# A change to a kernel

A Trainium2 kernel in raw Bass for eight cores. Each change is traced through the code before it is run; then its result is given, and at the end why.

## The reference

~~~python
import jax, jax.numpy as jnp
from jax import lax
import numpy as np
D_MODEL = 1024
BATCH = 2
SEQ = 8192
DEPTH = 1
MLA_HEADS = 8
MLA_Q_LORA = 256
MLA_KV_LORA = 128
MLA_NOPE_DIM = 64
MLA_ROPE_DIM = 32
MLA_V_DIM = 64
FOX_HEADS = 8
FOX_HEAD_DIM = 64
D_FF = 4 * D_MODEL
Q_BLOCK = 128
ROPE_THETA = 10000.0
NORM_EPS = 1e-6
MAX_POS_OFFSET = 1024
FORGET_BIAS_LO = 1.0
FORGET_BIAS_HI = 6.0
IN_SPLITS = (MLA_Q_LORA, MLA_KV_LORA, MLA_ROPE_DIM,
             FOX_HEADS * FOX_HEAD_DIM, FOX_HEADS * FOX_HEAD_DIM, FOX_HEADS * FOX_HEAD_DIM,
             FOX_HEADS, D_MODEL, D_MODEL)
D_IN = sum(IN_SPLITS)
FORGET_COL_START = sum(IN_SPLITS[:6])
kernel_name = "hybrid_mla_fox_gated_block"
def rms_norm(x, g):
    xf = x.astype(jnp.float32)
    y = xf * lax.rsqrt(jnp.mean(xf * xf, axis=-1, keepdims=True) + NORM_EPS)
    return (y * g.astype(jnp.float32)).astype(x.dtype)
def rope(x, positions):
    half = x.shape[-1] // 2
    inv_freq = ROPE_THETA ** (-jnp.arange(half, dtype=jnp.float32) / half)
    ang = positions.astype(jnp.float32)[:, None, :, None] * inv_freq
    cos, sin = jnp.cos(ang), jnp.sin(ang)
    xf = x.astype(jnp.float32)
    x1, x2 = xf[..., :half], xf[..., half:]
    out = jnp.concatenate([x1 * cos - x2 * sin, x2 * cos + x1 * sin], axis=-1)
    return out.astype(x.dtype)
def causal_block_attention(q, k, v, scale, log_f_cum=None):
    B, H, S, _ = q.shape
    dv = v.shape[-1]
    n_blocks = S // Q_BLOCK
    kf = k.astype(jnp.float32)
    vf = v.astype(jnp.float32)
    k_pos = jnp.arange(S)
    def one_block(i):
        start = i * Q_BLOCK
        qb = lax.dynamic_slice_in_dim(q, start, Q_BLOCK, axis=2).astype(jnp.float32)
        s = jnp.einsum('bhqd,bhkd->bhqk', qb, kf) * scale
        if log_f_cum is not None:
            fq = lax.dynamic_slice_in_dim(log_f_cum, start, Q_BLOCK, axis=2)
            s = s + fq[..., :, None] - log_f_cum[..., None, :]
        q_pos = start + jnp.arange(Q_BLOCK)
        mask = k_pos[None, :] <= q_pos[:, None]
        s = jnp.where(mask, s, -jnp.inf)
        p = jax.nn.softmax(s, axis=-1)
        return jnp.einsum('bhqk,bhkd->bhqd', p, vf)
    out = lax.map(one_block, jnp.arange(n_blocks))
    out = jnp.moveaxis(out, 0, 2).reshape(B, H, S, dv)
    return out.astype(v.dtype)
def split_heads(t, n_heads):
    B, S, _ = t.shape
    return t.reshape(B, S, n_heads, -1).transpose(0, 2, 1, 3)
def merge_heads(t):
    B, H, S, d = t.shape
    return t.transpose(0, 2, 1, 3).reshape(B, S, H * d)
def setup_inputs(seed: int = 0) -> dict:
    key = jax.random.key(seed)
    ks = jax.random.split(key, 20)
    L = DEPTH
    def w(k, shape, fan_in):
        return jax.random.normal(k, shape, jnp.float32) * fan_in ** -0.5
    def gain(k, shape):
        return 1.0 + 0.05 * jax.random.normal(k, shape, jnp.float32)
    x = jax.random.normal(ks[0], (BATCH, SEQ, D_MODEL), jnp.float32)
    offset = jax.random.randint(ks[1], (BATCH, 1), 0, MAX_POS_OFFSET, dtype=jnp.int32)
    positions = (offset + jnp.arange(SEQ, dtype=jnp.int32)[None, :]).astype(jnp.int32)
    b_in = 0.02 * jax.random.normal(ks[2], (L, D_IN), jnp.float32)
    forget_bias = jnp.linspace(FORGET_BIAS_LO, FORGET_BIAS_HI, FOX_HEADS, dtype=jnp.float32)
    b_in = b_in.at[:, FORGET_COL_START:FORGET_COL_START + FOX_HEADS].add(forget_bias)
    return {
        "x": x,
        "positions": positions,
        "ln_pre_mix": gain(ks[3], (L, D_MODEL)),
        "ln_post_mix": gain(ks[4], (L, D_MODEL)),
        "ln_pre_mlp": gain(ks[5], (L, D_MODEL)),
        "ln_post_mlp": gain(ks[6], (L, D_MODEL)),
        "w_in": w(ks[7], (L, D_MODEL, D_IN), D_MODEL),
        "b_in": b_in,
        "q_a_norm": gain(ks[8], (L, MLA_Q_LORA)),
        "w_uq": w(ks[9], (L, MLA_Q_LORA, MLA_HEADS * (MLA_NOPE_DIM + MLA_ROPE_DIM)), MLA_Q_LORA),
        "kv_a_norm": gain(ks[10], (L, MLA_KV_LORA)),
        "w_uk": w(ks[11], (L, MLA_KV_LORA, MLA_HEADS * MLA_NOPE_DIM), MLA_KV_LORA),
        "w_uv": w(ks[12], (L, MLA_KV_LORA, MLA_HEADS * MLA_V_DIM), MLA_KV_LORA),
        "w_o_mla": w(ks[13], (L, MLA_HEADS * MLA_V_DIM, D_MODEL), MLA_HEADS * MLA_V_DIM),
        "w_o_fox": w(ks[14], (L, FOX_HEADS * FOX_HEAD_DIM, D_MODEL), FOX_HEADS * FOX_HEAD_DIM),
        "w_out": w(ks[15], (L, D_MODEL, D_MODEL), D_MODEL),
        "w_ff1": w(ks[16], (L, D_MODEL, D_FF), D_MODEL),
        "w_ff2": w(ks[17], (L, D_FF, D_MODEL), D_FF),
    }
def reference(x, positions, ln_pre_mix, ln_post_mix, ln_pre_mlp, ln_post_mlp,
              w_in, b_in, q_a_norm, w_uq, kv_a_norm, w_uk, w_uv,
              w_o_mla, w_o_fox, w_out, w_ff1, w_ff2):
    split_idx = [int(v) for v in np.cumsum(IN_SPLITS)[:-1]]
    for l in range(DEPTH):
        h = rms_norm(x, ln_pre_mix[l])
        z = jnp.einsum('bsd,de->bse', h, w_in[l]) + b_in[l]
        (c_q, c_kv, k_r, fq, fk, fv, f_logit, ga_logit, gb_logit) = jnp.split(z, split_idx, axis=-1)
        c_q = rms_norm(c_q, q_a_norm[l])
        q_full = split_heads(jnp.einsum('bsr,re->bse', c_q, w_uq[l]), MLA_HEADS)
        q_nope, q_rot = q_full[..., :MLA_NOPE_DIM], q_full[..., MLA_NOPE_DIM:]
        q_rot = rope(q_rot, positions)
        c_kv = rms_norm(c_kv, kv_a_norm[l])
        k_nope = split_heads(jnp.einsum('bsr,re->bse', c_kv, w_uk[l]), MLA_HEADS)
        v_mla = split_heads(jnp.einsum('bsr,re->bse', c_kv, w_uv[l]), MLA_HEADS)
        k_rot = rope(k_r[:, None, :, :], positions)
        B, H, S, _ = k_nope.shape
        q_mla = jnp.concatenate([q_nope, q_rot], axis=-1)
        k_mla = jnp.concatenate([k_nope, jnp.broadcast_to(k_rot, (B, H, S, MLA_ROPE_DIM))], axis=-1)
        o_mla = causal_block_attention(q_mla, k_mla, v_mla, (MLA_NOPE_DIM + MLA_ROPE_DIM) ** -0.5)
        y_mla = jnp.einsum('bse,ed->bsd', merge_heads(o_mla), w_o_mla[l])
        q_fox = split_heads(fq, FOX_HEADS)
        k_fox = split_heads(fk, FOX_HEADS)
        v_fox = split_heads(fv, FOX_HEADS)
        log_f = jax.nn.log_sigmoid(f_logit.astype(jnp.float32))
        log_f_cum = jnp.cumsum(log_f, axis=1).transpose(0, 2, 1)
        o_fox = causal_block_attention(q_fox, k_fox, v_fox, FOX_HEAD_DIM ** -0.5, log_f_cum)
        y_fox = jnp.einsum('bse,ed->bsd', merge_heads(o_fox), w_o_fox[l])
        merged = jax.nn.sigmoid(ga_logit) * y_mla + jax.nn.sigmoid(gb_logit) * y_fox
        mix_out = jnp.einsum('bsd,de->bse', merged, w_out[l])
        x = x + rms_norm(mix_out, ln_post_mix[l])
        h2 = rms_norm(x, ln_pre_mlp[l])
        u = jnp.einsum('bsd,df->bsf', h2, w_ff1[l])
        m = jnp.einsum('bsf,fd->bsd', jnp.square(jax.nn.relu(u)), w_ff2[l])
        x = x + rms_norm(m, ln_post_mlp[l])
    return x
~~~

## The kernel

This version passes the check below. Parts that the changes do not touch are left out, as marked.

~~~python
import contextlib
import itertools
import types
import numpy as np
import ml_dtypes
import concourse.bass as bass
import concourse.mybir as mybir
from concourse.bass_utils import run_bass_kernel_spmd
F32 = mybir.dt.float32
BF16 = mybir.dt.bfloat16
I32 = mybir.dt.int32
AF = mybir.ActivationFunctionType
ALU = mybir.AluOpType
S = 8192
# ... lines 15 to 21 stand in the diff
ACT_SHARE = (0.7, 0.4, 0.2, 0.1)
PI = float(np.pi)
C_CQ, C_CKV, C_KR, C_FQ, C_FK, C_FV, C_F, C_GA, C_GB = 0, 256, 384, 416, 928, 1440, 1952, 1960, 2984
class Tok:
    __slots__ = ("writers", "readers", "gen_deps")
    def __init__(self, after=()):
        self.writers = list(after)
        self.readers = []
        self.gen_deps = list(after)
def _snap(f):
    if f.__closure__ is None:
        return f
    cells = []
    for c in f.__closure__:
        try:
            cells.append(types.CellType(c.cell_contents))
        except ValueError:
            cells.append(c)
    return types.FunctionType(f.__code__, f.__globals__, f.__name__, f.__defaults__, tuple(cells))
_DEF_N = {"pe": 512, "act": 512, "dve": 512, "pool": 1024, "sp": 512}
WINDOW = 700
LAT = 170.0
DMA_RATE = 230.0
DMA_FIX = 1900.0
class _Cap:
    def dma_start(self, out=None, in_=None, **kw):
        return max(out.nbytes(), in_.nbytes())
def _cost(eng, dma, n):
    if dma:
        return 560.0 if eng == "pool" else 320.0
    if n is None:
        n = _DEF_N[eng]
    if eng == "pe":
        return max(n, 64) / 2.4 + 3.0
    if eng == "act":
        return n / 1.2 + 100.0
    if eng == "dve":
        return n / 0.96 + 90.0
    if eng == "pool":
        return n / 0.46 + 150.0
    return 50.0
class Ins:
    __slots__ = ("eng", "fn", "idx", "deps", "sig", "signo", "dma", "dsem", "dval", "dprev", "cost", "seg", "bar", "nosig", "nb")
    def __init__(self, eng, fn, dma):
        self.eng = eng
        self.fn = fn
        self.dma = dma
        self.cost = 0.0
        self.seg = 0
        self.bar = False
        self.nosig = False
        self.nb = 0
        self.deps = []
        self.sig = False
        self.signo = 0
        self.dsem = None
        self.dval = 0
        self.dprev = None
class Prog:
    ENGS = ("pe", "act", "dve", "pool", "sp")
    NRING = 12
    def __init__(self):
        self.ins = []
        self.last = {e: None for e in self.ENGS}
        self.dmas_since_barrier = []
        self.seg = 0
    def _add(self, eng, fn, reads, writes, dma, cow=(), track=True, n=None):
        i = Ins(eng, _snap(fn), dma)
        i.idx = len(self.ins)
        i.cost = _cost(eng, dma, n)
        i.seg = self.seg
        i.nosig = not track
        deps = {}
        for t in reads:
            for w in t.writers:
                deps[w.idx] = w
        for t in writes:
            g = list(t.writers) + list(t.readers)
            for w in g:
                deps[w.idx] = w
# ... lines 102 to 117 left out
        if dma:
            i.nb = i.fn(_Cap())
# ... lines 120 to 123 left out
    def op(self, eng, fn, reads=(), writes=(), cow=(), track=True, n=None):
        return self._add(eng, fn, reads, writes, False, cow, track, n)
    def dma(self, q, fn, reads=(), writes=(), cow=()):
        return self._add(q, fn, reads, writes, True, cow)
    def reschedule(self, segs):
# ... lines 129 to 138 left out
        for k, i in enumerate(new):
            i.idx = k
    def _list_schedule(self, lst):
        bars = [i for i in lst if i.bar]
        ops = [i for i in lst if not i.bar]
        pos = {id(i): k for k, i in enumerate(ops)}
        users = [[] for _ in ops]
        indeg = [0] * len(ops)
        for k, i in enumerate(ops):
# ... lines 148 to 156 left out
        for k, i in enumerate(ops):
# ... lines 158 to 168 left out
        while remaining:
# ... lines 170 to 175 left out
            for e in stale:
# ... lines 177 to 180 left out
                for k in ready[e]:
                    if k >= lim:
                        continue
                    st = depready[k]
                    if ops[k].dma and hl > st:
                        st = hl
                    if st < ef:
                        st = ef
                    if cand is None or (st, k) < cand:
                        cand = (st, k)
# ... lines 191 to 197 left out
            st, k = pick
# ... lines 199 to 202 left out
            if i.dma:
                eng_free[e] = st + i.cost
                pipe = max(pipe, st + i.cost) + i.nb / DMA_RATE
                f = pipe + DMA_FIX
                dma_hist[e].append(f)
            else:
                f = st + i.cost
# ... lines 210 to 233 left out
        self.sim_fin = {id(i): fin[k] for k, i in enumerate(ops)}
# ... lines 235 to 321 left out
def build_program(dbg=False):
    nc = bass.Bass("TRN2", target_bir_lowering=False)
    P = Prog()
# ... lines 325 to 333 left out
    mask_h = din("maskT", [128, 64], BF16)
# ... lines 335 to 381 left out
    def bcast_rows(h, off, n):
        return bass.AP(h, off, [[0, 128], [1, n]])
    def colvec(h, off, nchunks, p=128):
        return bass.AP(h, off, [[1, p], [p, nchunks]])
    def mk_alloc(es, side="left"):
        def sb(name, shape, dt):
            return es.enter_context(nc.sbuf_tensor(name, list(shape), dt, side=side))
        return sb
    with contextlib.ExitStack() as es0:
# ... lines 391 to 395 left out
        ident = sb0("ident", [128, 128], BF16)
# ... lines 397 to 399 left out
        t_ident, t_identf, t_cst = [Tok() for _ in range(3)]
        gain_hs = [g_pre_mix_h, g_post_mix_h, g_pre_mlp_h, g_post_mlp_h]
        def load_gains(sbx, name, idxs, after=()):
            gt = sbx(name, [128, len(idxs), D], F32)
            tk = Tok(after)
            for k, gi in enumerate(idxs):
# ... lines 406 to 411 left out
        P.op("dve", lambda e: e.tensor_copy(out=ident[:], in_=identf[:]), [t_identf], [t_ident])
# ... lines 413 to 433 left out
        def normA(x_ap, x_tok, g_ap, g_tok, xn_t, ring):
            st, st_tok = new_stat()
            xk, xtok = ring.next()
            P.op("act", lambda e: e.activation(out=xn_t[:, xk, :], in_=x_ap, func=AF.Square, accum_out=st[:, 0:1]), [x_tok], [st_tok, xtok], n=1024)
            rstd_from_ss(st[:, 0:1], D, [st_tok], st[:, 2:4], st_tok)
            P.op("dve", lambda e: e.scalar_tensor_tensor(out=xn_t[:, xk, :], in0=x_ap, scalar=st[:, 2:3], in1=g_ap,
# ... lines 440 to 444 left out
        SP = [esPS.enter_context(nc.psum_tensor(f"sp{k}", [128, 1024], F32)) for k in range(2)]
# ... lines 446 to 453 left out
        y_all = y_own + [ybank(SP[k], 512 * h_, sp_toks[k][h_]) for k in range(2) for h_ in range(2)] + [ybank(OA[k], 0, oa_toks[k]) for k in range(2)]
# ... lines 455 to 457 left out
            return yb["list"][yb["i"] % len(yb["list"])]
        def normB(xn_t, xk, xtok, dst_ap, dst_tok):
            _, pb, ptok = ynext()
            for fc in range(8):
                P.op("pe", lambda e: e.transpose(out=pb[:, fc * 128:(fc + 1) * 128], in_=xn_t[:, xk, fc * 128:(fc + 1) * 128],
                                                identity=ident[:]), [xtok, t_ident], [ptok], n=128)
            evac_copy(dst_ap, pb.rearrange("p (c t) -> p c t", c=8), [ptok], [dst_tok], n=1024)
        NKV = 3
        NVV = 2
        NQ = 4
        KT = sbX("KT", [96, NKV, 2048], BF16)
        VV = sbX("VV", [128, NVV, 2080], BF16)
        QQ = sbX("QQ", [96, NQ, 512], BF16)
        k_toks = [Tok() for _ in range(NKV)]
        v_toks = [Tok() for _ in range(NVV)]
        q_toks = [Tok() for _ in range(NQ)]
        maskT = sbX("maskTs", [128, 64], BF16)
        t_mask = Tok()
        P.dma("sp", lambda e: e.dma_start(out=maskT[:], in_=mask_h.ap()), [], [t_mask])
        NPT = 4
        PT = sbX("PT", [128, NPT, 1024], BF16)
        PT_ring = Ring(NPT)
        osb = sbX("osb", [65, 2, 512], F32)
        osb_ring = Ring(2)
        def piece_groups(j, q):
            if q < j:
                banks = [[(b, 0, 512, False)] for b in range(16 * q, 16 * q + 16)]
            else:
                base = 16 * j
                banks = [[(base, 0, 512, True)]]
                for w in range(1, 8):
                    banks.append([(base + 16 - w, 512 - 32 * w, 32 * w, True), (base + w, 32 * w, 512 - 32 * w, True)])
                banks.append([(base + 8, 256, 256, True)])
            return [banks[i:i + 2] for i in range(0, len(banks), 2)]
        pieces = [(j, pr, q, a) for j in range(4) for pr in range(8) for q in range(j + 1) for a in range(2)]
        piece_no = {pc: k for k, pc in enumerate(pieces)}
        loaded = [0, 0]
        def q_slot(j, pr, a):
            return (2 * (j * 8 + pr) + a) % NQ
        def load_piece(k):
            j, pr, q, a = pieces[k]
            mixer, h = pr // 4, 2 * (pr % 4) + a
            s_ = k % NKV
            cols = slice(q * 2048, (q + 1) * 2048)
            if q == 0:
                qc = slice(j * 512, (j + 1) * 512)
                qs = q_slot(j, pr, a)
                if mixer == 0:
                    P.dma("sp", lambda e: e.dma_start(out=QQ[0:96, qs, :], in_=QTm[h, :, qc]), [t_Qm[j]], [q_toks[qs]])
                else:
                    P.dma("sp", lambda e: e.dma_start(out=QQ[0:64, qs, :], in_=QTf[h * 64:(h + 1) * 64, qc]), [t_Qf[j]], [q_toks[qs]])
                    P.dma("sp", lambda e: e.dma_start(out=QQ[64:70, qs, :], in_=bass.AP(QFX, h * NOWN + j * 512, [[8 * NOWN, 6], [1, 512]])), [t_Qx[j]], [], [q_toks[qs]])
            Km, tKm, Kx, tKx, dx = (KTm, t_Km, KR[:, cols], t_KR, 96) if mixer == 0 else (KTf, t_Kf, bass.AP(KFX, h * S + q * 2048, [[8 * S, 6], [1, 2048]]), t_Kx, 70)
            P.dma("sp", lambda e: e.dma_start(out=KT[0:64, s_, :], in_=Km[h * 64:(h + 1) * 64, cols]), [tKm[q]], [k_toks[s_]])
            P.dma("sp", lambda e: e.dma_start(out=KT[64:dx, s_, :], in_=Kx), [tKx[q]], [], [k_toks[s_]])
            if a == 0:
                vs = (k // 2) % NVV
                Vs, tV = (Vm, t_Vm) if mixer == 0 else (Vf, t_Vf)
                P.dma("sp", lambda e: e.dma_start(out=VV[:, vs, :], in_=Vs[pr % 4, :, q * 2080:(q + 1) * 2080]), [tV[q]], [v_toks[vs]])
        def loads_upto(k, lim):
            while loaded[0] <= k and loaded[0] < lim:
                load_piece(loaded[0])
                loaded[0] += 1
        LAG = 2
        infl = []
        sp_i = [-1]
        piece_lim = [0]
        def qk_exp(j, pr, q, a, grp, first, last):
            mixer = pr // 4
            dk = 96 if mixer == 0 else 70
            scale = float(96 ** -0.5) if mixer == 0 else 0.125
            qs = q_slot(j, pr, a)
            pn = piece_no[(j, pr, q, a)]
            ks = pn % NKV
            sp_i[0] += 1
            sp = sp_i[0] % 2
            st = sp_toks[sp]
            loads_upto(pn, len(pieces))
            tot = 0
            for bi, bank in enumerate(grp):
# ... lines 538 to 554 stand in the diff
            mixer, h = pr // 4, 2 * (pr % 4) + a
            u = mixer * 8 + h
            otok = oa_toks[a]
            pn = piece_no[(j, pr, q, a)]
            vs = (pn // 2) % NVV
            for bi, bank in enumerate(grp):
                off = bi * 512
                for ki, (kb, c0, N, win) in enumerate(bank):
                    st_ = first and bi == ki == 0
                    sp_ = last and bi == len(grp) - 1 and ki == len(bank) - 1
                    vo = ((kb % 16) * 2 + a) * 65
                    P.op("pe", lambda e: e.matmul(OA[a][0:65, c0:c0 + N], lhsT=VV[:, vs, vo:vo + 65], rhs=PT[:, pt_, off:off + N],
                                                  start=st_, stop=sp_), [pttok, v_toks[vs]], [otok], n=N)
                    off += N
            loads_upto(pn + NKV - 1, piece_lim[0])
            if last:
                sk, stok = osb_ring.next()
                P.op("dve", lambda e: e.tensor_copy(out=osb[:, sk, :], in_=OA[a][0:65, :]), [otok], [stok])
                P.dma("sp", lambda e: e.dma_start(out=OT[mixer, h * 64:(h + 1) * 64, j * 512:(j + 1) * 512], in_=osb[0:64, sk, :]), [stok], [], [t_OT[j]])
                P.dma("sp", lambda e: e.dma_start(out=DEN.ap()[j, u:u + 1, :], in_=osb[64:65, sk, :]), [stok], [], [t_DEN[j]])
        def x_steps(j):
            out = []
            for pr in range(8):
                for q in range(j + 1):
                    groups = piece_groups(j, q)
                    for a in range(2):
                        for gi, grp in enumerate(groups):
                            cols = sum(b[2] for bank in grp for b in bank)
                            def step(pr=pr, q=q, a=a, grp=grp, first=(q == 0 and gi == 0), last=(q == j and gi == len(groups) - 1)):
                                qk_exp(j, pr, q, a, grp, first, last)
                                if len(infl) > LAG:
                                    pv()
                            out.append((2 * cols / 2.4, step))
            return out
        def x_flush():
            while infl:
                pv()
        def merge(xs, ys, delay=0.0, end=0.97, after_y=None):
            tx, ty = sum(c for c, _ in xs), sum(c for c, _ in ys)
            i = k = 0
            dx, dy = 0.0, 0.0
            while i < len(xs) or k < len(ys):
                if k == len(ys) and after_y is not None:
                    after_y()
                    after_y = None
                fx = 2.0 if i >= len(xs) else (dx - delay * tx) / ((end - delay) * tx)
                fy = 3.0 if k >= len(ys) else dy / ty
                if fy <= fx:
                    dy += ys[k][0]
                    ys[k][1]()
                    k += 1
                else:
                    dx += xs[i][0]
                    xs[i][1]()
                    i += 1
        esY = contextlib.ExitStack()
        sbY = mk_alloc(esY)
        XS = 4
        xt = sbY("xt", [128, XS, D], F32)
        xt_ring = Ring(XS)
        xn = sbY("xn", [128, 2, D], BF16)
        xn_ring = Ring(2)
        hT = sbY("hT", [128, 2, 8, 512], BF16)
        hT_toks = [[Tok() for _ in range(4)] for _ in range(2)]
        gbcA, t_gbcA = load_gains(sbY, "gbcA", [0])
        hTo = sbY("hTo", [128, 8, 512], BF16)
        t_hTo = Tok()
        tilesA, normed = {}, {}
        def sA_load(p, t):
            r0 = p * 512
            k, tk = xt_ring.next()
            P.dma("sp", lambda e: e.dma_start(out=xt[:, k, :], in_=xb[r0 + t * 128:r0 + (t + 1) * 128, :]), [], [tk])
            tilesA[(p, t)] = (k, tk)
        def sA_normA(p, t):
            k, tk = tilesA[(p, t)]
            normed[(p, t)] = normA(xt[:, k, :], tk, gbcA[:, 0, :], t_gbcA, xn, xn_ring)
        def sA_normB(p, t):
            xk, xtok = normed[(p, t)]
            normB(xn, xk, xtok, hT[:, p % 2, :, t * 128:(t + 1) * 128], hT_toks[p % 2][t])
        def own_cols(c, t):
# ... lines 635 to 646 left out
        def wload(dst, src, tk, after=()):
# ... lines 648 to 682 left out
        for _, h_, off, C_ in col_specs:
            P.dma("act", lambda e: e.dma_start(out=rowt[r_:r_ + C_, :], in_=bass.AP(h_, off, [[128, C_], [1, 128]])), [], [], [t_rowt])
# ... lines 685 to 772 left out
        def rope_piece(dst, tok_dst, n0):
            ang, tq = eg[:, 0, 0:512], eg[:, 0, 512:1024]
            ki = qtmp[:].rearrange("p a b c -> p (a b c)").bitcast(I32)
            ta = eg_ring.toks[0]
            a3 = ang.rearrange("p (n f) -> p n f", n=16)
            posb3 = bass.AP(posf, n0, [[80, 128], [1, 16], [0, 32]])
            invb3 = bass.AP(rc, 0, [[64, 128], [0, 16], [1, 32]])
            shb3 = bass.AP(rc, 32, [[64, 128], [0, 16], [1, 32]])
# ... lines 781 to 783 left out
            P.op("dve", lambda e: e.tensor_copy(out=ki, in_=tq), [ta], [t_qtmp])
            P.op("dve", lambda e: e.tensor_copy(out=tq, in_=ki), [t_qtmp], [ta])
# ... lines 786 to 795 left out
        def chunk_slots(p):
# ... lines 797 to 809 left out
            def vproj(t):
# ... lines 811 to 813 left out
                dst = bass.AP(vst, t * 130, [[4 * 520, 128], [520, 4], [65, 2], [1, 64]])
# ... lines 815 to 875 left out
            def ckn_T():
                _, pb, ytk = ynext()
                for t in range(4):
                    P.op("pe", lambda e: e.transpose(out=pb[:, t * 128:(t + 1) * 128], in_=ckn[:, t, :], identity=ident[:]), [ckn_toks[t], t_ident], [ytk], n=128)
# ... lines 880 to 892 left out
            def krot_T():
                _, pb, ytk = ynext()
                for t in range(4):
                    P.op("pe", lambda e: e.transpose(out=pb[0:32, t * 128:(t + 1) * 128], in_=krot[:, t, :], identity=ident[:]), [t_krot, t_ident], [ytk], n=128)
# ... lines 897 to 904 left out
            def uvproj(t):
                yp, _, ytk = ynext()
                P.op("pe", lambda e: e.matmul(yp, lhsT=ckvT[:, t * 128:(t + 1) * 128], rhs=wuv[:], start=True, stop=True), [t_ckvT, t_wuv], [ytk])
                dst = bass.AP(vmst, t * 130, [[4 * 520, 128], [520, 4], [65, 2], [1, 64]])
# ... lines 909 to 917 left out
        def q_steps(k):
# ... lines 919 to 926 left out
            def cq_mm(t):
# ... lines 928 to 933 left out
                st, st_tok = new_stat()
                P.op("act", lambda e: e.activation(out=cqn[:, t, :], in_=cq[:, ck, :], func=AF.Square, accum_out=st[:, 0:1]), [ctok], [st_tok, cqn_toks[t]], n=256)
                rstd_from_ss(st[:, 0:1], 256, [st_tok], st[:, 2:4], st_tok)
                P.op("dve", lambda e: e.tensor_scalar(out=cqn[:, t, :], in0=cq[:, ck, :], scalar1=st[:, 2:3], scalar2=None, op0=ALU.mult),
                     [ctok, st_tok], [cqn_toks[t]], n=256)
            def cq_T(half):
                _, pb, ytk = ynext()
                for tt in range(2):
                    t = half * 2 + tt
                    for lc in range(2):
                        P.op("pe", lambda e: e.transpose(out=pb[:, (lc * 2 + tt) * 128:(lc * 2 + tt + 1) * 128], in_=cqn[:, t, lc * 128:(lc + 1) * 128], identity=ident[:]),
                             [cqn_toks[t], t_ident], [ytk], n=128)
# ... lines 946 to 949 left out
            def qfull(t):
# ... lines 951 to 961 left out
                sn = bass.AP(cso, n * 32, [[16 * 32, 128], [0, 8], [1, 16]])
                co = bass.AP(cso, n * 32 + 16, [[16 * 32, 128], [0, 8], [1, 16]])
# ... lines 964 to 971 left out
            def q_T(t):
                _, pb, ytk = ynext()
                for h in range(8):
                    P.op("pe", lambda e: e.transpose(out=pb[0:96, h * 128:(h + 1) * 128], in_=qb[:, t % 2, h * 96:(h + 1) * 96], identity=ident[:]),
                         [qb_toks[t % 2], t_ident], [ytk], n=128)
# ... lines 977 to 1014 left out
        def rope_pool(dst, tok_dst, n0):
            kq = eg[:, 0, 0:512].rearrange("p (n f) -> p n f", n=16)
            ta = eg_ring.toks[0]
            posb3 = bass.AP(posf, n0, [[80, 128], [1, 16], [0, 32]])
            invb3 = bass.AP(rc, 0, [[64, 128], [0, 16], [1, 32]])
            shb3 = bass.AP(rc, 32, [[64, 128], [0, 16], [1, 32]])
# ... lines 1021 to 1173 left out
        def load_ot(j, mixer, kc):
# ... lines 1175 to 1178 left out
            P.dma("sp", lambda e: e.dma_start(out=den[:, dk_, :], in_=bass.AP(DEN, j * 8192 + pr * 1024, [[8, 128], [1, 8]])), [t_DEN[j]], [dtok])
            P.op("dve", lambda e: e.reciprocal(out=den[:, dk_, :], in_=den[:, dk_, :]), [dtok], [dtok], n=60)
            P.dma("sp", lambda e: e.dma_start(out=bass.AP(RDN, j * 8192 + pr * 1024, [[8, 128], [1, 8]]), in_=den[:, dk_, :]), [dtok], [rd])
# ... lines 1182 to 1184 left out
            for hh in range(2):
                ro = j * 8192 + (pr * 2 + hh) * 512
                P.dma("sp", lambda e: e.dma_start(out=rbc[64 * hh:64 * hh + 64, bk, :], in_=bass.AP(RDN, ro, [[0, 64], [1, 512]])), [rd],
# ... lines 1188 to 1213 left out
        def W(j, t):
# ... lines 1215 to 1224 left out
            st, st_tok = new_stat()
            P.op("act", lambda e: e.activation(out=junk, in_=x1t[:, x1k, :], func=AF.Square, accum_out=st[:, 0:1]), [x1tok], [st_tok] + rl_ring.toks, n=1024)
            rstd_from_ss(st[:, 0:1], D, [st_tok], st[:, 2:4], st_tok)
            P.op("dve", lambda e: e.scalar_tensor_tensor(out=x1t[:, x1k, :], in0=x1t[:, x1k, :], scalar=st[:, 2:3], in1=gbcB[:, 0, :], op0=ALU.mult, op1=ALU.mult),
# ... lines 1229 to 1265 left out
        for k, (_, st_) in enumerate(xs3[n_p * 7:]):
# ... lines 1267 to 1274 left out
        y_ff = [ybank(SP[k], 512 * h_, sp_toks[k][h_]) for k in range(2) for h_ in range(2)]
# ... lines 1276 to 1299 left out
        with contextlib.ExitStack() as es3b:
# ... lines 1301 to 1305 left out
                    self.n = n
                    self.toks = [T3() for _ in range(n)]
                    self.i = -1
            wff2b = sb4("wff2b", [128, 16, D], BF16)
            w2_toks = wow_toks + [T3() for _ in range(16)]
            x1l = sb4("x1l", [128, 2, D], F32)
            x1l_ring = Ring3(2)
            yo = sb4("yo", [128, 2, D], F32)
            yo_ring = Ring3(2)
            junk = sb4("junk2", [128, D], BF16)
            t_junk = [T3(), T3()]
            gbcC, t_gbcC = load_gains(sb4, "gbcC", [3], aft3)
            def w2(kc):
                return wow[:, kc, :] if kc < 16 else wff2b[:, kc - 16, :]
            def load_x1(row0):
                xk, xtok = x1l_ring.next()
                P.dma("sp", lambda e: e.dma_start(out=x1l[:, xk, :], in_=X1[row0:row0 + 128, :]), [t_X1], [xtok])
                return xk, xtok
            for kc in range(32):
                P.dma("sp", lambda e: e.dma_start(out=w2(kc), in_=FF2b[:, kc * D:(kc + 1) * D]), [t_FF2b], [w2_toks[kc]])
            for j in range(4):
                if j:
                    for oc in range(32):
                        FF1(oc, "pool" if oc % 2 else "dve")
                if j + 1 < 4:
                    load_h2(j + 1)
                nxt_x = load_x1(j * 512)
                for t in range(4):
                    row0 = j * 512 + t * 128
                    xk, xtok = nxt_x
                    if t + 1 < 4:
                        nxt_x = load_x1(row0 + 128)
                    pks = []
                    for hf in range(2):
                        yp, _, ytk = ynext()
                        for kc in range(32):
                            P.op("pe", lambda e: e.matmul(yp, lhsT=aT[:, kc, t * 128:(t + 1) * 128], rhs=w2(kc)[:, hf * 512:(hf + 1) * 512],
                                                          start=(kc == 0), stop=(kc == 31)), [aT_toks[kc], w2_toks[kc]], [ytk])
                        pks.append((yp, ytk))
                    st, st_tok = new_stat()
                    for hf in range(2):
                        yp, ytk = pks[hf]
                        P.op("act", lambda e: e.activation(out=junk[:, hf * 512:(hf + 1) * 512], in_=yp, func=AF.Square, accum_out=st[:, hf:hf + 1]),
                             [ytk], ([st_tok, t_junk[hf]] if hf == 0 else [t_junk[hf]]), ([] if hf == 0 else [st_tok]))
                    P.op("dve", lambda e: e.tensor_tensor(out=st[:, 0:1], in0=st[:, 0:1], in1=st[:, 1:2], op=ALU.add), [st_tok], [st_tok], n=1)
                    rstd_from_ss(st[:, 0:1], D, [st_tok], st[:, 2:4], st_tok)
                    yk, ytok = yo_ring.next()
                    for hf in range(2):
                        yp, ytk = pks[hf]
                        P.op("dve", lambda e: e.scalar_tensor_tensor(out=yo[:, yk, hf * 512:(hf + 1) * 512], in0=yp, scalar=st[:, 2:3],
                                                                    in1=gbcC[:, 0, hf * 512:(hf + 1) * 512], op0=ALU.mult, op1=ALU.mult),
                             [ytk, st_tok, t_gbcC], ([ytok] if hf == 0 else []), ([] if hf == 0 else [ytok]))
                    P.op("pool", lambda e: e.tensor_tensor(out=yo[:, yk, :], in0=yo[:, yk, :], in1=x1l[:, xk, :], op=ALU.add), [ytok, xtok], [ytok])
                    P.dma("sp", lambda e: e.dma_start(out=outp[row0:row0 + 128, :], in_=yo[:, yk, :]), [ytok], [], [t_out])
            P.op("sp", lambda e: None, [t_out], [], track=False)
            P.reschedule(RESCHED_SEGS)
            run_engine = P.emit(sems)
            with nc.Block() as block:
                @block.sync
                def _(e):
                    run_engine("sp", e)
                @block.tensor
                def _(e):
                    run_engine("pe", e)
                @block.scalar
                def _(e):
                    run_engine("act", e)
                @block.vector
                def _(e):
                    run_engine("dve", e)
                @block.gpsimd
                def _(e):
                    run_engine("pool", e)
        esM.close()
        esR.close()
        esPS.close()
    return nc
def _perm(g):
    own = 32 * g + np.arange(32)
    return np.concatenate([own, np.setdiff1d(np.arange(128), own)])
# ... lines 1386 to 1392 stand in the diff
    ropec = np.ascontiguousarray(np.broadcast_to(rc[None, :], (128, 64))).astype(np.float32)
    tri = np.ascontiguousarray((pm[:, None] <= pm[None, :]).astype(np.float32))
    return maskT, ropec, tri
_NC_CACHE = {}
def kernel(x, positions, ln_pre_mix, ln_post_mix, ln_pre_mlp, ln_post_mlp, w_in, b_in, q_a_norm, w_uq,
           kv_a_norm, w_uk, w_uv, w_o_mla, w_o_fox, w_out, w_ff1, w_ff2, _dbg=False):
    x = np.asarray(x, np.float32)
    positions = np.asarray(positions, np.int32)
    if _dbg not in _NC_CACHE:
        _NC_CACHE[_dbg] = build_program(dbg=_dbg)
    nc = _NC_CACHE[_dbg]
    f32 = lambda a: np.ascontiguousarray(np.asarray(a, np.float32))
    w = f32(w_in[0])
    def kp(a, K):
        return np.ascontiguousarray(a.reshape(K, 128, a.shape[1]).transpose(1, 0, 2).reshape(128, -1))
    def kpm(a, K):
        n = a.shape[1] // 128
        return np.ascontiguousarray(a.reshape(K, 128, n, 128).transpose(2, 1, 0, 3).reshape(n, 128, K * 128))
    wc = np.concatenate([w[:, C_CKV:C_CKV + 160], w[:, C_F:C_F + 8]], axis=1)
    shared = {
        "w_c": kp(wc, 8), "w_fk": kpm(w[:, C_FK:C_FK + 512], 8), "w_fv": kp(w[:, C_FV:C_FV + 512], 8),
        "w_fq": kpm(w[:, C_FQ:C_FQ + 512], 8), "w_cq": kp(w[:, C_CQ:C_CQ + 256], 8),
        "w_g": kpm(w[:, C_GA:C_GA + 2048], 8).reshape(2048, 1024), "b_in": f32(b_in[0]),
        "ln_pre_mix": f32(ln_pre_mix[0]), "ln_post_mix": f32(ln_post_mix[0]),
        "ln_pre_mlp": f32(ln_pre_mlp[0]), "ln_post_mlp": f32(ln_post_mlp[0]),
        "q_a_norm": f32(q_a_norm[0]), "kv_a_norm": f32(kv_a_norm[0]),
        "w_uq": kp(f32(w_uq[0]), 2), "w_uk": f32(w_uk[0]), "w_uv": f32(w_uv[0]),
        "w_o_mla": kp(f32(w_o_mla[0]), 4), "w_o_fox": kp(f32(w_o_fox[0]), 4), "w_out": kp(f32(w_out[0]), 8),
        "w_ff1": kp(f32(w_ff1[0]), 8), "w_ff2": kp(f32(w_ff2[0]), 32),
    }
    in_maps = []
    own_idx = []
    for c in range(8):
        b, g = c // 4, c % 4
        idx = (128 * np.arange(64)[:, None] + 32 * g + np.arange(32)[None, :]).reshape(-1)
        own_idx.append((b, idx))
        maskT, ropec, tri = _host_consts(g)
        m = dict(shared)
        pm = _perm(g)
        m["xb"] = np.ascontiguousarray(x[b].reshape(64, 128, D)[:, pm].reshape(S, D))
        m["xo"] = np.ascontiguousarray(x[b][idx])
        m["posb"] = np.ascontiguousarray(positions[b].reshape(64, 128)[:, pm].T)
        m["poso"] = np.ascontiguousarray(positions[b][idx].reshape(16, 128).T)
        m["triP"] = tri
        m["maskT"] = maskT
        m["ropec"] = ropec
        in_maps.append(m)
    res = run_bass_kernel_spmd(nc, in_maps, core_ids=list(range(8)))
    out = np.empty((2, S, D), np.float32)
    for c in range(8):
        b, idx = own_idx[c]
        out[b, idx] = np.asarray(res.results[c]["out"], np.float32)
    if _dbg:
        return out, res.results
    return out
~~~

## The check

Each version is built for the chip and then run in the instruction-level simulator with its race detector on. The run must end, and the outputs must be finite and agree with the reference within bounds. A version can fail by a data race, a semaphore race, a deadlock, NaN or inf, wrong values, a read of memory that it has not written, or a refusal by the build. The simulator fills memory that was never written with NaN and refuses most reads of bytes that still belong to an earlier tile.

## Change 1, to the kernel above

~~~diff
--- before.py
+++ after.py
@@ -15,7 +15,6 @@
 D = 1024
 NOWN = 2048
 DFF = 4096
-MASKV = -3.0e5
 RESCHED_SEGS = (0, 1)
 EPS = 1e-6
 PH_END = (0, 0.92, 0.95, 0.97)
@@ -538,17 +537,18 @@
                 off = 0
                 for ki, (kb, c0, N, win) in enumerate(bank):
                     P.op("pe", lambda e: e.matmul(SP[sp][:, bi * 512 + off:bi * 512 + off + N], lhsT=KT[0:dk, ks, (kb % 16) * 128:(kb % 16 + 1) * 128],
-                                                  rhs=QQ[0:dk, qs, c0:c0 + N], start=(ki == 0), stop=(not win)),
+                                                  rhs=QQ[0:dk, qs, c0:c0 + N], start=(ki == 0), stop=(ki == len(bank) - 1)),
                          [k_toks[ks], q_toks[qs]], ([st[bi]] if ki == 0 else []), ([] if ki == 0 else [st[bi]]), n=N)
                     off += N
-                if bank[0][3]:
-                    nb = len(bank)
-                    mo = bass.AP(SP[sp], bi * 512, [[1024, 128], [bank[0][2], nb], [1, 32]])
-                    P.op("pe", lambda e: e.matmul(mo, lhsT=ident[:], rhs=maskT[:, 0:32 * nb].rearrange("p (a b) -> p a b", a=nb),
-                                                  start=False, stop=True), [t_ident, t_mask], [], [st[bi]], n=64)
                 tot += off
             pt_, pttok = PT_ring.next()
             P.op("act", lambda e: e.activation(out=PT[:, pt_, 0:tot], in_=SP[sp][:, 0:tot], func=AF.Exp, scale=scale), st[0:len(grp)], [pttok], n=tot)
+            for bi, bank in enumerate(grp):
+                if bank[0][3]:
+                    nb = len(bank)
+                    mo = bass.AP(PT, pt_ * 1024 + bi * 512, [[NPT * 1024, 128], [bank[0][2], nb], [1, 32]])
+                    P.op("dve", lambda e: e.tensor_tensor(out=mo, in0=mo, in1=maskT[:, 0:32 * nb].rearrange("p (a b) -> p a b", a=nb), op=ALU.min),
+                         [pttok, t_mask], [pttok], n=64)
             infl.append((j, pr, q, a, grp, pt_, pttok, first, last))
         def pv():
             j, pr, q, a, grp, pt_, pttok, first, last = infl.pop(0)
@@ -1386,7 +1386,7 @@
 def _host_consts(g):
     q = 32 * g + np.arange(32)
     pm = _perm(g)
-    m = np.where(pm[:, None] <= q[None, :], 0.0, MASKV).astype(np.float32)
+    m = np.where(pm[:, None] <= q[None, :], 3.3895e38, 0.0).astype(np.float32)
     maskT = np.ascontiguousarray(np.concatenate([m, m], axis=1)).astype(ml_dtypes.bfloat16)
     invf = (10000.0 ** (-np.arange(16, dtype=np.float32) / 16.0)).astype(np.float32)
     rc = np.concatenate([invf, invf, np.zeros(16, np.float32), np.full(16, np.pi / 2, np.float32)])
~~~

### Trace

1. Hunks in order.
 - Header: `MASKV` is deleted.
 - `qk_exp`: the score matmul's `stop` becomes `ki == len(bank) - 1`. The PE mask matmul into `SP[sp]` (reading `ident`, `maskT`, joining `st[bi]`) is removed. After the Exp, a DVE `tensor_tensor` min works in place on `PT` slot `pt_`, with tokens `pttok` and `t_mask`.
 - `_host_consts`: mask values go from 0 / -3e5 to 3.3895e38 / 0.

2. `MASKV`: its one printed use, in `_host_consts`, is replaced. Uses inside the omitted lines cannot be seen. This closes on the printed lines.

3. PSUM flags. For a two-entry bank with w=3, the entries are (base+13, 512-96=416, 96) and (base+3, 96, 416).
 - The first matmul has start True and clears the bank's bits. The second has start False and overwrites columns 96..511, where the bits are clear.
 - Stop is now False, then True. Does columns 0..95 lacking a stop matter? The Trainium skill (PSUM) says `last_mm` has no observable effect.
 - The old mask matmul's stop also covered only 64 of the 512 columns, and Exp read all of them. A single-entry bank gets stop True.
 - The removed matmul was a joint writer of `st[bi]`. Exp still reads `st[0:len(grp)]`, whose writers are the remaining score matmuls. No wait is orphaned.

4. Address of `mo`. `PT` is [128, 4, 1024], so a row is 4096 = `NPT * 1024` elements, and dim 0 steps exactly one row.
 - First bank (base, 0, 512): nb=1, columns 0..31, which are the queries of block base. Correct.
 - w=1: step 32, so windows are 0..31 (key block base+15, query column 480) and 32..63 (base+1, query column 32). Correct.
 - w=7: entries have N=224 and 288, so windows are at 0 and 224 (base+9 at query 288, base+7 at query 224). Correct.
 - Nine banks make groups 2,2,2,2,1. The last is (base+8, 256, 256) with bi=0, tot=256, window 0..31. Correct.
 - Largest end is slot 3, bi=1: 3072+512+224+32 = 3840, below 4096.
 - Every group's earlier bank is a full 512, so `bi * 512` agrees between `SP` and the copied `PT[:, pt_, 0:tot]`. All window bytes were written by Exp.

5. Operand legality. Both inputs and the output are bf16 in SBUF, shaped [128, nb, 32]. `maskT` has 64 columns and nb is at most 2. Both inputs start at partition 0, so the two-quadrant hang cannot arise. `tensor_tensor` has no 2-port mode, and input and output name identical addresses, so the split-half overlap problem does not apply. `_snap` freezes `mo` and `nb` at each `P.op`.

6. Ordering. Exp writes `pttok`. The min reads and writes `pttok`, and `_add` takes `t.writers` for reads, so DVE depends on ACT. `pv` reads `[pttok, v_toks[vs]]`, and it is queued in `infl` only after the min ops are recorded, so PE depends on the min.
 - With two banks, could PE wait only for the second min? The second writes `pttok` and depends on the first through the writers. VectorE is strict FIFO by the Trainium skill (ScalarE/VectorE queues). The two windows are disjoint (offsets 0 and 512), so no same-engine read-after-write exists.
 - Slot reuse: four groups later, Exp writes `pttok` and takes writers and readers, which covers min and PV. `maskT` is read under `t_mask`, written by its DMA. How `emit` turns these into waits is in omitted lines.
 - New edges run forward in program order (ACT to DVE to PE), so no cycle is formed.

7. Mask value. The largest bf16 is about 3.38953e38 and the spacing there is about 1.3e36, so 3.3895e38 rounds to that maximum, not to inf. Polarity: `pm <= q` keeps min(p, huge)=p; otherwise min(p, 0)=0, since p is not negative. The ones column in `VV` sums the masked `PT`, so the denominator agrees.

8. Can Exp overflow before masking? Masked entries now reach Exp raw. MLA scores have spread about 1. For FoX, a future key gives `fq - fk` positive, over at most 127 positions, because the window is one 128-key block.
 - Head 0 has bias 1 and logits of spread about 1, so mean -log_f is about 0.41 and the sum about 52, with deviation about 4. An extreme is near 67, plus a score of 5 or 6, giving about 73.
 - The fp32 and bf16 limit is about 88. exp(73) is about 5e31, finite. Even an inf would become 0 under min. Other heads have larger bias and smaller sums.
 - Kept entries are as before, and min does not change their bf16 value.

9. No fault was found. The riskiest access is the raw future-key Exp in FoX head 0, closed by the 128-position window and, for the stored value, by `op=ALU.min` against 0. Second is the in-place `PT` write, closed by `[pttok, t_mask], [pttok]` ahead of `infl.append`. The forecast is that the version passes.

Verdict before the run: it passes the check (chance of passing: 88 in 100).

### Result

The version passed the check. It also gave the right result on a Trainium2 chip.

## Why change 1 passed

A near version produced NaN or inf:

~~~text
NonfiniteError: maskT has 1056 nonfinite elements, 12.890625%
~~~

From that version to this one:

~~~diff
--- before.py
+++ after.py
@@ -16,5 +16,4 @@
 NOWN = 2048
 DFF = 4096
-MASKV = -3.0e5
 RESCHED_SEGS = (0, 1)
 EPS = 1e-6
@@ -1388,5 +1387,5 @@
     q = 32 * g + np.arange(32)
     pm = _perm(g)
-    m = np.where(pm[:, None] <= q[None, :], np.inf, 0.0).astype(np.float32)
+    m = np.where(pm[:, None] <= q[None, :], 3.3895e38, 0.0).astype(np.float32)
     maskT = np.ascontiguousarray(np.concatenate([m, m], axis=1)).astype(ml_dtypes.bfloat16)
     invf = (10000.0 ** (-np.arange(16, dtype=np.float32) / 16.0)).astype(np.float32)
~~~

The place most likely to break is the "keep" value of the mask. In-place `op=ALU.min` needs an upper bound that leaves every kept weight alone, and infinity is the natural choice. The near version used it: `np.where(pm[:, None] <= q[None, :], np.inf, 0.0)`.

The message counts 1056 nonfinite elements in `maskT`. For g = 0 the own rows give 32·33/2 = 528 kept pairs, and the other 96 rows give none. Since `m` is concatenated twice, that makes 1056 of 128·64 = 8192, or 12.890625%. The fault is therefore the operand itself, not a computed weight. The rule comes from the message: nonfinite contents of `maskT` are refused, even if min would hide them.

`3.3895e38` rounds to the largest finite bf16, so `maskT` stays finite and min(p, huge) = p. The value 0.0 makes masked weights exactly 0, which also removes them from the denominator column of `VV`.

The windows of `mo` start at offset 0 and at `bank[0][2]`, matching the packed columns. `[pttok, t_mask], [pttok]` places each min after Exp and before `pv` reads the slot. Raw future scores should also give a finite exp. The pass shows that they did no harm for the test's inputs, but not how large the raw values were; other inputs were not run.

The trace in hindsight. The forecast was right. Step 7 decided it, by rounding 3.3895e38 to the bf16 maximum rather than inf; steps 4 and 6 closed the addresses and the order. Step 8 rests on an estimate from the input distribution and on left-out lines that build the FoX bias rows. Its remark that an inf "would become 0 under min" holds for the arithmetic, but the message shows that nonfinite contents can themselves be refused. Step 6 rests on the left-out parts of `_add` and `emit`, and step 2 on unseen uses of `MASKV`. The simulator result settles these for the check, and the separate chip run gave right values.

To carry over. When an additive mask becomes a min mask after Exp, check that the keep value stays finite in the mask's dtype, that the masked value is exactly 0, and that raw masked scores keep Exp finite.
